# A change to a kernel

A Trainium2 kernel in raw Bass. Each change is traced through the code before it is run; then its result is given, and at the end why.

## The inputs

From the reference program:

~~~python
D_MODEL = 2048
BATCH = 1
SEQ = 256
DEPTH = 1
GDN_HEAD_DIM = 128
GDN_HEADS = D_MODEL // GDN_HEAD_DIM
GDN_WIDTH = GDN_HEADS * GDN_HEAD_DIM
CONV_K = 4
CHUNK = 64
SWA_HEAD_DIM = 64
SWA_Q_HEADS = D_MODEL // SWA_HEAD_DIM
SWA_KV_HEADS = SWA_Q_HEADS // 8
SWA_Q_WIDTH = SWA_Q_HEADS * SWA_HEAD_DIM
SWA_KV_WIDTH = SWA_KV_HEADS * SWA_HEAD_DIM
WINDOW = 128
N_BRANCH = 2
D_FF = 4 * D_MODEL
PROJ_SIZES = (3 * GDN_WIDTH, GDN_WIDTH, GDN_HEADS, GDN_HEADS, SWA_Q_WIDTH, SWA_KV_WIDTH, SWA_KV_WIDTH, N_BRANCH * D_MODEL)
D_IN = 3 * GDN_WIDTH + GDN_WIDTH + 2 * GDN_HEADS + SWA_Q_WIDTH + 2 * SWA_KV_WIDTH + N_BRANCH * D_MODEL
NORM_EPS = 1e-6
kernel_name = "hybrid_gdn_swa_gated_parallel_trunk"
_drawn_inputs = setup_inputs
def setup_inputs(seed: int = 0) -> dict:
    key = jax.random.key(seed)
    ks = jax.random.split(key, 16)
    f32 = jnp.float32
    nrm = lambda k, shape, scale: jax.random.normal(k, shape, f32) * scale
    dt = jnp.exp(jax.random.uniform(ks[5], (DEPTH, GDN_HEADS), f32, np.log(1e-3), np.log(1e-1)))
    return {
        "x": jax.random.normal(ks[0], (BATCH, SEQ, D_MODEL), f32),
        "norm1_g": 1.0 + nrm(ks[1], (DEPTH, D_MODEL), 0.02),
        "w_in": nrm(ks[2], (DEPTH, D_MODEL, D_IN), D_MODEL ** -0.5),
        "conv_w": nrm(ks[3], (DEPTH, CONV_K, 3 * GDN_WIDTH), CONV_K ** -0.5),
        "a_log": jnp.log(jax.random.uniform(ks[4], (DEPTH, GDN_HEADS), f32, 1.0, 16.0)),
        "dt_bias": dt + jnp.log(-jnp.expm1(-dt)),
        "gdn_norm_g": 1.0 + nrm(ks[6], (DEPTH, GDN_HEAD_DIM), 0.02),
        "attn_sinks": nrm(ks[7], (DEPTH, SWA_Q_HEADS), 0.5),
        "w_branch_gdn": nrm(ks[8], (DEPTH, GDN_WIDTH, D_MODEL), GDN_WIDTH ** -0.5),
        "w_branch_swa": nrm(ks[9], (DEPTH, SWA_Q_WIDTH, D_MODEL), SWA_Q_WIDTH ** -0.5),
        "w_out": nrm(ks[10], (DEPTH, D_MODEL, D_MODEL), D_MODEL ** -0.5),
        "norm2_g": 1.0 + nrm(ks[11], (DEPTH, D_MODEL), 0.02),
        "w_ff_up": nrm(ks[12], (DEPTH, D_MODEL, D_FF), D_MODEL ** -0.5),
        "w_ff_down": nrm(ks[13], (DEPTH, D_FF, D_MODEL), D_FF ** -0.5),
        "final_norm_g": 1.0 + nrm(ks[14], (D_MODEL,), 0.02),
    }
def setup_inputs(seed=0):
    import zlib
    import numpy as np
    out = dict(_drawn_inputs(seed))
    spreads = {}
    factors = {'norm1_g': 4.347,
     'gdn_norm_g': 8.0,
     'attn_sinks': 142.203,
     'norm2_g': 12.745,
     'final_norm_g': 21.416}
    for name, (base, spread) in spreads.items():
        noise = np.random.default_rng([zlib.crc32(name.encode()), seed]).standard_normal(out[name].shape)
        drawn = base * np.exp(spread * noise) if base else spread * noise
        out[name] = jnp.asarray(drawn.astype(out[name].dtype))
    for name, factor in factors.items():
        out[name] = (out[name] * factor).astype(out[name].dtype)
    return out
~~~

## The kernel

This version passes the check below. Parts that the changes do not touch are left out, as marked.

~~~python
from contextlib import ExitStack
import concourse.bass as bass
from concourse import mybir
import numpy as np
ALU = mybir.AluOpType
ACT = mybir.ActivationFunctionType
F32 = mybir.dt.float32
F32R = mybir.dt.float32r
AX_X = mybir.AxisListType.X
P = 128
T = 256
NT = T // P
D = 2048
KT = D // P
DFF = 4 * D
NB = 512
HG = 4
NG = 4
C = 64
NCH = T // C
U = NT * HG
HQ = 8
CK = 2
CPO = KT // CK
# ... lines 25 to 28 left out
LEVELS = 5
# ... lines 30 to 34 left out
FF_UP, FF_DOWN = 8, 4
CH_FF = OUT_FF * CPO
CH_HALF = FF_UP * CPO + FF_DOWN * 2 * CPO
N_CHUNKS = CH_FF + 2 * CH_HALF
G, BETA, BHALF, K_OUT, Q_OUT, K_DEC, DCOL, CHDEC0, CHDEC1 = range(9)
M_AT, M_X, M_U, M_V, M_B0, M_B1, M_KQ = range(7)
# ... lines 41 to 56 left out
DVE_TAPS = {ITEM_K: (-3, 0, 0), ITEM_Q: (8, 8, 16), ITEM_V: (31, 31, 31)}
DVE_SILU = {ITEM_K: 5, ITEM_Q: 16, ITEM_V: 33}
DVE_ROWS, DVE_NK, DVE_KQ, DVE_KK, DVE_EYE, DVE_KQM, DVE_NQ, DVE_VB, DVE_Z = 4, 7, 11, 14, 17, 19, 22, 35, 38
DVE_INV = (21, 21, 24, 31, 34)
DVE_RH, DVE_O, DVE_S = (37, 41, 49, 52), (38, 45, 49, 56), (38, 47, 52, None)
# ... lines 62 to 68 stand in the diff
            return where.enter_context(nc.sbuf_tensor(name, shape, dt))
        def sem(name):
            return ctx.enter_context(nc.semaphore(name))
        masks = sb("masks_sb", [P, 5 * P + 12 * C])
        colp = sb("colp_sb", [P, 48 * 4 + 2 * KT + 3])
# ... lines 74 to 88 left out
        with ExitStack() as mixers:
            og_hi = sb("og_hi", [P, KT, T], F32R, mixers)
            og_lo = sb("og_lo", [P, KT, T], F32R, mixers)
            with ExitStack() as gdn:
                rawg = sb("rawg", [P, 4, NT, NB], where=gdn)
                cT = sb("cT", [P, HG, T], where=gdn)
# ... lines 95 to 98 left out
                zs = sb("zs", [P, HG, T], where=gdn)
                mats = sb("mats", [P, 7, U, C], where=gdn)
                solve = sb("solve", [P, U, 2, C], where=gdn)
# ... lines 102 to 106 left out
            with ExitStack() as swa:
                os_hi = sb("os_hi", [P, KT, T], F32R, swa)
                os_lo = sb("os_lo", [P, KT, T], F32R, swa)
                gb = sb("gb", [P, NT, NB], where=swa)
                qfix = sb("qfix", [P, NT, NB], where=swa)
                qTs = sb("qTs", [P, 4, T], where=swa)
                kfix = sb("kfix", [P, T], where=swa)
                vfix = sb("vfix", [P, NT, C], where=swa)
                dist = sb("dist_sb", [P, 3 * P], where=swa)
# ... lines 116 to 122 stand in the diff
                lsum = sb("lsum", [P, HQ, 2], where=swa)
                esink = sb("esink", [P, HQ, 2], where=swa)
        with ExitStack() as mlp:
            act_hi = sb("act_hi", [P, 32, T], F32R, mlp)
            act_lo = sb("act_lo", [P, 32, T], F32R, mlp)
            rbuf = sb("rbuf", [P, 2, NT, NB], where=mlp)
            nat = sb("nat", [P, NT, D], where=mlp)
            fgain = sb("fgain_sb", [P, D], where=mlp)
        acc = ctx.enter_context(nc.psum_tensor("acc", [P, 2, NT, NB], F32))
        J = ctx.enter_context(nc.psum_tensor("J", [P, 4, NB], F32))
# ... lines 133 to 143 left out
        Q_SCALE, GATE_SCALE = 3, 4
        RH = mats[:, M_B0].rearrange("p u c -> p (u c)")
        VO = mats[:, M_V].rearrange("p u c -> p (u c)")
        qnT, vbT = (a[:].rearrange("p t n -> p (t n)").rearrange("p (h t) -> p h t", h=HG) for a in (qn, vb))
        zs2 = zs[:].rearrange("p h t -> p (h t)")
# ... lines 149 to 152 left out
        def halves():
            return [(slice(ck * C, ck * C + C), slice((1 - ck) * C, (2 - ck) * C)) for ck in range(2)]
        qn3, kn3, vb3 = (a[:].rearrange("p t (h e) -> p (t h) e", h=HG) for a in (qn, kn, vb))
        cT2 = cT[:].rearrange("p h t -> p (h t)")
        cTu = cT[:].rearrange("p h (t e) -> p (h t) e", t=NT)
        nat1 = rawg[:].rearrange("p a t n -> p (a t n)").rearrange("p (t d) -> p t d", t=NT)
        w_ba_sb = zs[:].rearrange("p h t -> p (h t)")[:, 0:512]
        ba = vb[:].rearrange("p t n -> p (t n)")
        baT = kn[0:32, 0, 0:T]
# ... lines 162 to 167 stand in the diff
        def wide(a, n):
            return a.unsqueeze(2).broadcast_to([a.shape[0], a.shape[1], n])
        def over(a, n):
            return a.unsqueeze(1).broadcast_to([a.shape[0], n, a.shape[1]])
        step_begun = sem("step_begun")
        ident_in, colp_in = sem("ident_in"), sem("colp_in")
        params_in, x_in, x_back, raw_in = sem("params_in"), [sem(f"x_in{i}") for i in range(4)], [sem(f"x_back{i}") for i in range(4)], [sem(f"raw_in{i}") for i in range(RING)]
        hi_ready, lo_ready, chunk_used = sem("hi_ready"), sem("lo_ready"), sem("chunk_used")
        ssq_x, sum_link, sum_ready, half_ready, r_x = (
            sem(n) for n in ("ssq_x", "sum_link", "sum_ready", "half_ready", "r_x"))
        turn_T, turn_hi, turn_lo = sem("turn_T"), sem("turn_hi"), sem("turn_lo")
        wba_ready, ba_done, baT_ready, ba_T, ba_link, ba_act = (
            sem(n) for n in ("wba_ready", "ba_done", "baT_ready", "ba_T", "ba_link", "ba_act"))
        g_ready, decay_done, sc_ready = sem("g_ready"), sem("decay_done"), sem("sc_ready")
        rawg_a, rawg_d, cw_ready, par_ready = sem("rawg_a"), sem("rawg_d"), sem("cw_ready"), sem("par_ready")
        front_T, conv_0, conv_tap, tanh_done, silu_done, back_T = (
            sem(n) for n in ("front_T", "conv_0", "conv_tap", "tanh_done", "silu_done", "back_T"))
        vb_done, nsq_done, nssq_done, nr_link, nr_done, norm_done = (
            sem(n) for n in ("vb_done", "nsq_done", "nssq_done", "nr_link", "nr_done", "norm_done"))
        qk_T, kq_a, kq_d = sem("qk_T"), sem("kq_a"), sem("kq_d")
        nq_done = sem("nq_done")
        rows_rhs, rows_done, arg_done, exp_done, mask_done = (
            sem(n) for n in ("rows_rhs", "rows_done", "arg_done", "exp_done", "mask_done"))
        kk_done, kqp_done, kqm_done, at_ready, x0_link, xu_link, u0_ready, bt_ready, vpass, vcopy, zpass, inv_done = (
            sem(n) for n in ("kk_done", "kqp_done", "kqm_done", "at_ready", "x0_link", "xu_link", "u0_ready", "bt_ready", "vpass", "vcopy", "zpass", "inv_done"))
        qt_done, qt_copied, kdec_done = sem("qt_done"), sem("qt_copied"), sem("kdec_done")
        s_ready, p1_done, rh_done, p2_done, vo_done, o_done, p3_done = (
            sem(n) for n in ("s_ready", "p1_done", "rh_done", "p2_done", "vo_done", "o_done", "p3_done"))
        osq_done, ossq_done, or_done, on_done, o_T, og_hi_done, og_lo_done = (
            sem(n) for n in ("osq_done", "ossq_done", "or_done", "on_done", "o_T", "og_hi_done", "og_lo_done"))
        kv_a, kv_d, kv_T, kT_done, sq_a, sq_d = (sem(n) for n in ("kv_a", "kv_d", "kv_T", "kT_done", "sq_a", "sq_d"))
        dist_in, qfix_done, fix_done, q_T, qT_a, qT_d = (
# ... lines 200 to 207 stand in the diff
        x_added, y_dve, y_act, y_out = sem("x_added"), sem("y_dve"), sem("y_act"), sem("y_out")
        half_used, half_added, nat_ready, nat_link = (sem(n) for n in ("half_used", "half_added", "nat_ready", "nat_link"))
        block = ctx.enter_context(nc.Block())
        @block.sync
        def _(sp):
# ... lines 213 to 237 left out
        def _(pe):
            mm, tr = nc.tensor.matmul, nc.tensor.transpose
# ... lines 240 to 245 left out
            def by_halves(c0, par, aT_hi, aT_lo, nch):
                for t in range(NT):
                    for c in range(nch - RING, nch):
                        if t == 0:
                            pe.wait_ge(lo_ready, c0 + (c + 1))
# ... lines 251 to 253 left out
            def output(c0, par, aT_hi, aT_lo, free, jobs=None, nch=CPO, h0=0, before=None, end=None, fine=None):
                for c in range(nch if end is None else end):
                    if before:
                        before(c)
                    pe.wait_ge(lo_ready, c0 + (c + 1))
                    if c == 0:
                        for s_free, v in free:
                            if not isinstance(v, int) or v > 0:
                                pe.wait_ge(s_free, v)
                    for k in range(CK):
                        for t in range(NT):
                            last = product(par, t, aT_hi, aT_lo, c, k, c == 0 and k == 0, c == nch - 1 and k == CK - 1)
                            if k == CK - 1 and t == NT - 1:
                                last.then_inc(chunk_used, 1)
                            if fine:
                                fine(NT * (h0 + c * CK + k) + t)
                        if jobs:
                            jobs(h0 + c * CK + k)
            def bank(k, i, src):
# ... lines 273 to 282 left out
            def turn_group(src, b0, sem_, dst_cols=None):
                for m in range(HG):
                    for t in range(NT):
                        ins = tr(J[:, b0 + m // 2, (m % 2) * T + t * P:(m % 2) * T + (t + 1) * P],
                                 src[:, t, m * P:(m + 1) * P], ident)
                ins.then_inc(sem_, 1)
            def k_step(s, g):
                if s == PE_FRONT[ITEM_K]:
# ... lines 291 to 293 left out
                    turn_group(rawg[:, ITEM_K], BANK[ITEM_K], front_T)
                if s == PE_BACK[ITEM_K]:
                    pe.wait_ge(silu_done, 4 * g + 1)
                    for t in range(NT):
# ... lines 298 to 310 stand in the diff
                    t, hd = divmod(u, HG)
                    for ck in range(2):
                        c = 2 * t + ck
                        kc = kq[:, hd, c * P + ck * C:c * P + ck * C + C]
                        oc = kq[:, hd, c * P + (1 - ck) * C:c * P + (1 - ck) * C + C] if other else kc
                        ins = mm(J[ck * C:ck * C + C, bank, u * C:(u + 1) * C], kc, oc, start=True, stop=True)
                ins.then_inc(done, 1)
            def gdn_step(s, g):
                k_step(s, g)
                if s == PE_ROWS:
# ... lines 321 to 323 left out
                    mm(J[:, 3], chunk_ones, mat(M_B1), start=True, stop=True).then_inc(rows_done, 1)
# ... lines 325 to 339 left out
                if s == PE_KQ:
                    pe.wait_ge(silu_done, 4 * g + 2)
                    inner(3, True, kqp_done)
                if s == PE_BACK[ITEM_Q]:
                    pe.wait_ge(kqm_done, g + 1)
# ... lines 345 to 353 left out
                if s == PE_BACK[ITEM_V]:
                    pe.wait_ge(silu_done, 4 * g + 3)
                    for t in range(NT):
                        for m in range(HG):
                            ins = tr(J[:, 2 + t, m * P:(m + 1) * P], cT[:, m, t * P:(t + 1) * P], ident)
                    ins.then_inc(back_T, 1)
                for lv in range(LEVELS):
                    if s == PE_INV_V[lv]:
                        pe.wait_ge(bt_ready, LEVELS * g + (lv + 1))
                        if lv:
                            pe.wait_ge(inv_done, LEVELS * g + lv)
# ... lines 365 to 382 stand in the diff
                    if s == PE_P1[c]:
                        pe.wait_ge(s_ready, NCH * g + (c + 1))
                        pe.wait_ge(silu_done, 4 * g + 2)
                        if c:
                            pe.wait_ge(o_done, NCH * g + (NCH + c))
                        for hd in range(HG):
                            ins = mm(J[:, 0, hd * P:(hd + 1) * P], kq[:, hd, c * P:(c + 1) * P], S[:, hd],
# ... lines 390 to 410 left out
            def swa_step(h, j):
                if h == 3:
                    pe.wait_ge(qfix_done, j + 1)
                    pe.wait_ge(fix_done, j + 1)
                    turn_group(qfix, 0, q_T)
                for i in range(PAIRS):
                    if h == PV[i]:
# ... lines 418 to 433 stand in the diff
                            for b in range(3):
                                ins = tr(J[:, 2 + pb, b * P:(b + 1) * P], prob[:, pb, b * P:(b + 1) * P], ident)
                        ins.then_inc(p_T, 1)
                for i in range(PAIRS):
                    if h == SCORE[i]:
# ... lines 439 to 442 left out
                        else:
                            pe.wait_ge(bias_done, PAIRS * j + i)
                        for pb in range(2):
                            r = slice(pb * C, pb * C + C)
# ... lines 447 to 455 stand in the diff
                    pe.wait_ge(wba_ready, 2)
                    for kt in range(KT):
                        w = slice(kt * 32, (kt + 1) * 32)
                        o = J[0:32, 1, 0:T]
                        mm(o, wba_hi[:, w], hT_hi[:, kt, :], start=(kt == 0), stop=False)
                        mm(o, wba_lo[:, w], hT_hi[:, kt, :], start=False, stop=False)
# ... lines 462 to 526 left out
            def mix1(j):
                c0 = j * (2 * CPO) + OUT_MIX1 * CPO
                output(c0, 1, hT_hi, hT_lo, [(gate_done, j)], lambda h: swa_step(h, j), h0=0)
                output(c0 + CPO, 0, og_hi, og_lo, [(sq_a, 4), (sq_d, 4), (merged, j)], lambda h: swa_step(h, j), h0=16)
            mix1(0)
            with pe.Fori(1, 4) as j:
                mix1(j)
            for j in range(4):
# ... lines 535 to 541 stand in the diff
                       turn_pair(2, i - 1, x_added, i) if i else turn_last(1, merged, 8),
                       before=turned_by(1) if i == 0 else None)
            def up_out(p, c0, prev, free, before=None, first=None):
                def job(h):
                    if first is not None:
# ... lines 547 to 553 left out
            for hf in range(2):
                c0, r0, x0 = CH_FF + hf * CH_HALF, FF_UP * hf, 4 + 4 * hf
# ... lines 556 to 577 left out
        def _(act):
            A = nc.scalar.activation
            def split(q, k):
# ... lines 581 to 586 left out
                A(w_hi[:, slot], raw[:, slot], ACT.Copy).then_inc(hi_ready, 1)
            def output(q0, jobs, epilogue, nch=CPO, h0=0, turned=None):
                for c in range(nch):
                    split(q0, c + AHEAD)
                    if turned is not None and c + 2 < CPO:
                        turn(turned, c + 2)
                    for k in range(CK):
                        if jobs:
                            jobs(h0 + c * CK + k)
                epilogue()
            def turn(k, i):
                dst = og_hi if k == 1 else hT_hi
                act.wait_ge(turn_T, 8 * k + i + 1)
                if k == 1:
                    A(dst[:, 2 * i:2 * i + 2, :], J[:, i % 4].rearrange("p (a t) -> p a t", a=2), ACT.Copy,
                      scale=0.5).then_inc(turn_hi, 1)
                    return
                for kk in range(2):
                    ins = A(dst[:, 2 * i + kk, :], J[:, i % 4, kk * T:(kk + 1) * T], ACT.Copy,
                            scale=gain_cols[k][:, 2 * i + kk:2 * i + kk + 1])
# ... lines 607 to 626 left out
            def conv(n, g, dst):
                act.wait_ge(front_T, 3 * g + (n + 1))
                for m in range(HG):
                    ins = A(dst[:, m], J[:, BANK[n] + m // 2, (m % 2) * T:(m % 2 + 1) * T], ACT.Copy,
                            scale=cwg[:, n, m, 3:4])
# ... lines 632 to 638 left out
            def k_step(h, g):
# ... lines 640 to 642 left out
                if h == ACT_TANH[ITEM_K]:
                    act.wait_ge(conv_tap, 9 * g + 3)
                    A(vbT, cT[:], ACT.Tanh, scale=0.5).then_inc(tanh_done, 1)
                if h == ACT_NSQ[ITEM_K]:
                    norm_squares(ITEM_K, g, kn3, 0)
            def gdn_step(h, g):
                k_step(h, g)
                if h == ACT_EXP:
# ... lines 651 to 653 left out
                    A(mat(M_B0), J[:, 3].rearrange("p (u c) -> p u c", u=U), ACT.Copy).then_inc(exp_done, 1)
# ... lines 655 to 661 left out
                if h == ACT_KQ:
                    act.wait_ge(qk_T, g + 1)
                    dst = kq[:, :, 0:T].rearrange("p h (a c) -> p h a c", a=4)[:, :, 0:4:3]
                    A(dst, J[:, 0].rearrange("p (h a c) -> p h a c", h=HG, a=2), ACT.Copy).then_inc(kq_a, 1)
                if h == ACT_TANH[ITEM_Q]:
                    act.wait_ge(conv_tap, 9 * g + 6)
                    A(vbT, qnT, ACT.Tanh, scale=0.5).then_inc(tanh_done, 1)
                if h == ACT_NSQ[ITEM_Q]:
                    norm_squares(ITEM_Q, g, qn3, 1)
                if h == ACT_CONV[ITEM_V]:
# ... lines 672 to 692 stand in the diff
                        act.wait_ge(p2_done, NCH * g + (c + 1))
                        A(VO, J[:, 1], ACT.Copy).then_inc(vo_done, 1)
                for t in range(NT):
                    if h == ACT_OSQ[t]:
                        act.wait_ge(qt_done, g + 1)
# ... lines 698 to 709 left out
            def swa_step(h, j):
                if h == 0:
                    act.wait_ge(sq_d, 4)
                    act.wait_ge(sq_a, 4)
                    A(qfix[:], xres[:, :, bass.ds(j * NB, NB)], ACT.Copy).then_inc(qfix_done, 1)
                if h == 3:
                    act.wait_ge(q_T, j + 1)
                    A(qTs[:, 0:2], J[:, 0].rearrange("p (a t) -> p a t", a=2), ACT.Copy).then_inc(qT_a, 1)
                for i in range(PAIRS):
                    if h == EXPS[i]:
                        act.wait_ge(negm_done, PAIRS * j + (i + 1))
                        if i:
                            act.wait_ge(p_T, PAIRS * j + i)
                        for pb in range(2):
                            s = 2 * i + pb
                            A(prob[:, pb, 0:P], sbuf_s[:, pb, 0:P], ACT.Exp, bias=negm[:, s, 0:1], accum_out=lsum[:, s, 0:1])
                            A(prob[:, pb, P:3 * P], sbuf_s[:, pb, P:3 * P], ACT.Exp, bias=negm[:, s, 1:2],
                              accum_out=lsum[:, s, 1:2])
                            ins = A(esink[:, s], negm[:, s], ACT.Exp, bias=slf[:, 1, s:s + 1])
                        ins.then_inc(exps_done, 1)
# ... lines 730 to 741 stand in the diff
            for k in range(AHEAD):
                split(0, k)
                if k < 2:
                    turn(0, k)
            tb, e, l, ea = ba[:, 64:96], ba[:, 128:160], ba[:, 160:192], ba[:, 192:224]
            ba3 = ba[:, 0:64].rearrange("p (t b h) -> p t b h", t=NT, b=2)
            def decay_step(h):
# ... lines 749 to 753 left out
                if h == 17:
                    act.wait_ge(params_in, 48)
                    A(wba_hi[:], w_ba_sb, ACT.Copy).then_inc(wba_ready, 1)
                if h == 22:
# ... lines 758 to 763 left out
                    A(e, e, ACT.Exp, scale=-1.0).then_inc(ba_act, 1)
# ... lines 765 to 780 left out
            def window(q0, jobs):
                for n in range(4):
                    def ops(n=n):
# ... lines 784 to 789 left out
                        else:
                            A(rawg[:, n, 0], acc[:, n % 2, 0], ACT.Copy, scale=row_scale(0, 0)).then_inc(rawg_a, 1)
# ... lines 792 to 811 left out
            for n in range(5):
                def ops(n=n):
                    if n == 0:
                        act.wait_ge(front_T, 3 * NG - 2)
                        A(kdup[:, 0].rearrange("p (k d c) -> p k d c", k=4, d=2),
                          acc[:, 0, 0, 0:T].rearrange("p (k c) -> p k c", k=4).unsqueeze(2).broadcast_to([P, 4, 2, C]), ACT.Copy,
                          scale=row_scale(0, 0))
                        A(vs[:, 0], acc[:, 0, 0, T:2 * T], ACT.Copy, scale=row_scale(0, 0)).then_inc(kv_a, 1)
                    else:
                        A(xres[:, 0, (n - 1) * NB:n * NB], acc[:, n % 2, 0], ACT.Copy,
                          scale=row_scale(Q_SCALE, 0)).then_inc(sq_a, 1)
                q = (OUT_SWA + n) * (CPO // RING)
                output(q, kv_step, read(q + CPO // RING, ops), h0=16 * n)
            def gate(par, k):
                def ops():
                    if not isinstance(k, int) or k > 0:
                        act.wait_ge(merged, k)
# ... lines 829 to 887 left out
            for t in range(NT):
# ... lines 889 to 892 left out
                A(nat[:, t, 2 * NB:3 * NB], nat[:, t, 2 * NB:3 * NB], ACT.Copy, scale=row_scale(2, t)).then_inc(y_act, 1)
        @block.vector
        def _(dve):
            V = nc.vector
            tt, ts, stt = V.tensor_tensor, V.tensor_scalar, V.scalar_tensor_tensor
            def split(q, k):
# ... lines 899 to 902 left out
                tt(w_lo[:, slot], raw[:, slot], w_hi[:, slot].bitcast(F32), ALU.subtract).then_inc(lo_ready, 1)
            def output(q0, jobs, epilogue, nch=CPO, h0=0, turned=None):
                for c in range(nch):
                    split(q0, c + AHEAD)
                    if turned is not None and c + 2 < CPO:
                        turn(turned, c + 2)
                    for k in range(CK):
                        if jobs:
                            jobs(h0 + c * CK + k)
                epilogue()
            def turn(k, i):
                hi, lo = (og_hi, og_lo) if k == 1 else (hT_hi, hT_lo)
# ... lines 915 to 931 left out
            def k_step(h, g):
                if h == DVE_CW:
                    V.tensor_copy(cwg[:], conv_w[:, :, bass.ds(g * HG, HG), :]).then_inc(cw_ready, 1)
# ... lines 935 to 937 left out
                if h == DVE_SILU[ITEM_K]:
                    dve.wait_ge(tanh_done, 4 * g + 1)
                    stt(out=cT[:], in0=vbT, scalar=1.0, in1=cT[:], op0=ALU.add, op1=ALU.mult).then_inc(silu_done, 1)
                if h == DVE_NK:
                    dve.wait_ge(nsq_done, 2 * g + 1)
                    ts(rg[:, 0], rg[:, 0], 1.0, 4 * EPS, ALU.mult, ALU.add).then_inc(nssq_done, 1)
            def gdn_step(h, g):
                if h == DVE_PAR:
                    dve.wait_ge(sc_ready, 1)
                    dve.wait_ge(ba_act, 6)
                    V.tensor_copy(scg[:].rearrange("p k t h -> p (k t) h"),
                                  sc[:].rearrange("p k t h -> p (k t) h")[:, :, bass.ds(g * HG, HG)]).then_inc(par_ready, 1)
                k_step(h, g)
                if h == DVE_ROWS:
                    dve.wait_ge(rows_done, g + 1)
                    tt(mat(M_V), J[:, 2].rearrange("p (u c) -> p u c", u=U), wide(scu(DCOL), C), ALU.subtract).then_inc(x0_link, 1)
                    dve.wait_ge(x0_link, g + 1)
                    ts(mat(M_X), mat(M_V), 0.0, None, ALU.min)
                    ts(mat(M_U), mat(M_V), 0.0, None, ALU.max).then_inc(arg_done, 1)
# ... lines 957 to 959 left out
                    V.tensor_copy(dst, J[:, 1].rearrange("p (h a c) -> p h a c", h=HG, a=2)).then_inc(kq_d, 1)
                if h == DVE_KK:
                    dve.wait_ge(kk_done, g + 1)
                    dve.wait_ge(mask_done, 6 * g + 6)
# ... lines 964 to 974 stand in the diff
                if h == DVE_SILU[ITEM_Q]:
                    dve.wait_ge(tanh_done, 4 * g + 2)
                    dst = kq[:].rearrange("p h (t e) -> p h t e", t=NT)[:, :, :, C:C + P]
                    src, th = (a.rearrange("p h (t e) -> p h t e", t=NT) for a in (qnT, vbT))
                    stt(out=dst, in0=th, scalar=1.0, in1=src, op0=ALU.add, op1=ALU.mult).then_inc(silu_done, 1)
                if h == DVE_KQM:
                    dve.wait_ge(kqp_done, g + 1)
                    dve.wait_ge(mask_done, 6 * g + 1)
                    tt(mat(M_KQ), J[:, 3].rearrange("p (u c) -> p u c", u=U), mat(M_KQ), ALU.mult).then_inc(kqm_done, 1)
                if h == DVE_NQ:
                    dve.wait_ge(nsq_done, 2 * g + 2)
                    f = 4 * EPS * P
                    for r, to in halves():
                        ins = ts(rg[to, 3], rg[r, 1], f, 4 * EPS * f, ALU.mult, ALU.add)
                    ins.then_inc(nq_done, 1)
                for s in (1, 2, 3):
                    if h == DVE_TAPS[ITEM_V][s - 1]:
# ... lines 992 to 998 stand in the diff
                        ins = tt(vb3[:, t * HG:(t + 1) * HG], J[:, 2 + t].rearrange("p (h e) -> p h e", h=HG),
                                 wide(scu(BHALF)[:, t * HG:(t + 1) * HG], P), ALU.mult)
                    ins.then_inc(vb_done, 1)
                if h == DVE_Z:
                    dve.wait_ge(tanh_done, 4 * g + 4)
                    stt(out=zs2, in0=zs2, scalar=1.0, in1=z_raw, op0=ALU.add, op1=ALU.mult).then_inc(silu_done, 1)
                for lv in range(LEVELS):
                    if h == DVE_INV[lv]:
                        dve.wait_ge(zpass, LEVELS * g + (lv + 1))
# ... lines 1008 to 1018 stand in the diff
                    t, ck = divmod(c, 2)
                    kr, qr = slice(ck * C, ck * C + C), slice((1 - ck) * C, (2 - ck) * C)
                    if h == DVE_RH[c]:
                        dve.wait_ge(p1_done, NCH * g + (c + 1))
# ... lines 1023 to 1043 left out
                if h == DVE_OSUM:
                    dve.wait_ge(osq_done, 2 * g + 2)
                    dve.wait_ge(nq_done, g + 1)
                    stt(out=rg[:, 2], in0=rg[:, 2], scalar=4.0 / P, in1=rg[:, 3], op0=ALU.mult, op1=ALU.add).then_inc(ossq_done, 1)
                if h == DVE_OSCALE:
                    dve.wait_ge(or_done, g + 1)
                    dve.wait_ge(silu_done, 4 * g + 4)
# ... lines 1051 to 1053 left out
                if h == DVE_OT:
                    dve.wait_ge(o_T, g + 1)
                    for b in range(2):
# ... lines 1057 to 1059 left out
                        hi, lo = (o[:, heads, :].rearrange("p h (t a c) -> p (h t) a c", t=NT, a=2) for o in (og_hi, og_lo))
# ... lines 1061 to 1064 left out
            def swa_step(h, j):
                if h == 0:
# ... lines 1067 to 1070 left out
                    V.tensor_copy(slf[:], rowp[:, 64:128].rearrange("p (a n) -> p a n", a=2)[:, :, bass.ds(j * HQ, HQ)]).then_inc(fix_done, 1)
# ... lines 1072 to 1074 left out
                for i in range(PAIRS):
                    pair = slice(2 * i, 2 * i + 2)
                    if h == SCORE[i]:
                        dve.wait_ge(score_done, PAIRS * j + (i + 1))
# ... lines 1079 to 1081 left out
                        else:
                            dve.wait_ge(exps_done, PAIRS * j + i)
# ... lines 1084 to 1086 left out
                        ins.then_inc(bias_done, 1)
                        dve.wait_ge(bias_done, PAIRS * j + (i + 1))
                        V.tensor_reduce(r3[:, pair], sbuf_s[:].rearrange("p s (a k) -> p s a k", a=3), AX_X, ALU.max).then_inc(max_link, 1)
                        dve.wait_ge(max_link, j * HQ + (2 * i + 1))
                        tt(r3[:, pair, 1:2], r3[:, pair, 1:2], r3[:, pair, 2:3], ALU.max).then_inc(max_link, 1)
                        dve.wait_ge(max_link, j * HQ + (2 * i + 2))
                        for n in (2 * i, 2 * i + 1):
                            ins = ts(negm[:, n], r3[:, n, 0:2], slf[:, 1, n:n + 1], -1.0, ALU.max, ALU.mult)
# ... lines 1095 to 1115 stand in the diff
                dve.wait_ge(sum_link, k + 1)
                ts(stat[:, 0:2], stat[:, 0:2], 1.0 / D, EPS, ALU.mult, ALU.add).then_inc(sum_ready, 1)
            def turn_last(k, then=None):
                def job(h):
                    if h == 4 or h == 6:
# ... lines 1121 to 1136 left out
            def decay_step(h):
                if h == 15:
                    row_sums(0)
                if h == 17:
                    dve.wait_ge(wba_ready, 1)
                    tt(wba_lo[:], w_ba_sb, wba_hi[:].bitcast(F32), ALU.subtract).then_inc(wba_ready, 1)
# ... lines 1143 to 1145 left out
                if h == 22:
# ... lines 1147 to 1151 left out
                    tt(a2.rearrange("p (t h) -> p t h", t=NT), ba3[:, :, 1], dt_bias.rearrange("p (t h) -> p t h", t=NT),
                       ALU.add).then_inc(ba_link, 1)
                    dve.wait_ge(ba_link, 2)
                    ts(mx, a2, 0.0, None, ALU.max).then_inc(ba_link, 1)
                    dve.wait_ge(ba_act, 4)
                    dve.wait_ge(ba_link, 3)
                    tt(mx, mx, l, ALU.add).then_inc(ba_link, 1)
                    dve.wait_ge(ba_link, 4)
                    stt(out=flat(G), in0=mx, scalar=-1.0, in1=ea, op0=ALU.mult, op1=ALU.mult).then_inc(g_ready, 1)
                    ts(flat(BETA), tb, 0.5, 0.5, ALU.mult, ALU.add)
                    ts(flat(BHALF), tb, 0.25, 0.25, ALU.mult, ALU.add).then_inc(ba_link, 1)
                    dve.wait_ge(g_ready, 1)
                    for ck in range(2):
                        ts(flat(CHDEC0 + ck), flat(G), chunk_sel[:, ck:ck + 1], None, ALU.mult).then_inc(g_ready, 1)
                if h == 32:
                    dve.wait_ge(ba_act, 5)
                    dve.wait_ge(ba_link, 5)
                    tt(flat(K_DEC), J[:, 1, 32:64], flat(DCOL), ALU.subtract).then_inc(ba_link, 1)
# ... lines 1170 to 1178 left out
            def window(q0, jobs):
                for n in range(4):
                    def ops(n=n):
# ... lines 1182 to 1187 left out
                        else:
                            ts(rawg[:, n, 1], acc[:, n % 2, 1], row_scale(0, 1), None, ALU.mult).then_inc(rawg_d, 1)
# ... lines 1190 to 1202 left out
            for n in range(5):
                def ops(n=n):
                    if n == 0:
# ... lines 1206 to 1209 left out
                        ts(vs[:, 1], acc[:, 0, 1, T:2 * T], row_scale(0, 1), None, ALU.mult).then_inc(kv_d, 1)
# ... lines 1211 to 1215 left out
            with dve.Fori(0, 4) as j:
                q = j * 4 + OUT_MIX1 * 2
                def merge():
# ... lines 1219 to 1223 left out
                    ins.then_inc(merged, 1)
                output(q, lambda h: swa_step(h, j), lambda: None, h0=0)
                output(q + 2, lambda h: swa_step(h, j), read(q + 4, merge), h0=16)
            for j in range(4):
                q = j * 4 + OUT_MIX2 * 2
                def merge(j=j):
# ... lines 1230 to 1235 left out
                    tt(dst, dst, gb[:], ALU.add).then_inc(merged, 1)
# ... lines 1237 to 1288 left out
            for t in range(NT):
                dve.wait_ge(half_used, t + 1)
                tt(xres[:, t, w3], xres[:, t, w3], acc[:, 1 - (FF_DOWN - 1) % 2, t], ALU.add).then_inc(half_added, 1)
# ... lines 1292 to 1304 left out
        def _(pool):
            tt, ts = nc.gpsimd.tensor_tensor, nc.gpsimd.tensor_scalar
# ... lines 1307 to 1362 left out
    same = (p[:, None] // C) == (p[None, :] // C)
# ... lines 1364 to 1369 left out
    for lv in range(LEVELS):
# ... lines 1371 to 1379 left out
def kernel(**inputs):
# ... lines 1381 to 1414 left out
    rows = [_np.tile(a["dt_bias"][0], 2), _np.tile(a["a_log"][0], 2), slopes, a["attn_sinks"][0]]
# ... lines 1416 to 1433 left out
~~~

## The check

Each version is built for the chip and then run in the instruction-level simulator with its race detector on. The run must end, and the outputs must be finite and agree with the reference within bounds. A version can fail by a data race, a semaphore race, a deadlock, NaN or inf, wrong values, a read of memory that it has not written, or a refusal by the build. The simulator fills memory that was never written with NaN and refuses most reads of bytes that still belong to an earlier tile. The race detector takes semaphore waits and drains, with what follows from them, as order. Queue order serves between TensorE's matmuls and transposes, except in the row-tile case below; on another engine it does not order a compute instruction's write after an earlier compute instruction's read, whatever the distance. It also counts as data races, when nothing orders them, two engines on one PSUM bank and 32-partition quadrant, reads included; two matmuls from different row tiles of one tiling mode into one bank and quadrant; and two Pool instructions in which different Q7 cores both read or both write the same 16 partitions, the cores being counted from each operand's start partition. A wait on an engine's compute instruction covers its earlier compute instructions. Most reads of SBUF or PSUM bytes last written under another tensor's name are refused, padding included.

## Change 1, to the kernel above

~~~diff
--- before.py
+++ after.py
@@ -62,7 +62,8 @@
 DVE_OSUM, DVE_OSCALE, DVE_OT = 59, 59, 63
 STEPS, HALVES = 64, 128
 PAIRS = HQ // 2
-SCORE, EXPS, PTURN, PV = (4, 10, 16, 22), (6, 12, 18, 24), (10, 16, 22, 27), (16, 22, 27, 30)
+SCORE, EXPS, PNORM = (4, 11, 17, 23), (6, 13, 19, 25), (9, 15, 21, 26)
+PTURN, PV = (11, 17, 23, 29), (17, 23, 29, 31)
 def hybrid_trunk(nc, x, weights, w_ba, colp_d, rowp_d, masks_d, dist_d, fgain_d, out):
     with ExitStack() as ctx:
         def sb(name, shape, dt=F32, where=ctx):
@@ -116,7 +117,6 @@
                 sbuf_s = sb("sbuf_s", [P, 2, 3 * P], where=swa)
                 prob = sb("prob", [P, 2, 3 * P], where=swa)
                 probT = sb("probT", [P, 2, 3 * P], where=swa)
-                oS = sb("oS", [P, NT, NB], where=swa)
                 slf = sb("slf", [P, 2, HQ], where=swa)
                 r3 = sb("r3", [P, HQ, 3], where=swa)
                 negm = sb("negm", [P, HQ, 2], where=swa)
@@ -162,6 +162,7 @@
         kdup = rawg[:, 0]
         def mat(i):
             return mats[:, i]
+        uq = zs2[:, 0:U * C].rearrange("p (u c) -> p u c", u=U)
         osq = [mat(i).rearrange("p (h a) c -> p h (a c)", h=HG) for i in (M_KQ, M_AT)]
         def scu(kind):
             return scg[:, kind].rearrange("p t h -> p (t h)")
@@ -200,8 +201,8 @@
             sem(n) for n in ("dist_in", "qfix_done", "fix_done", "q_T", "qT_a", "qT_d"))
         score_done, bias_done, max_link, negm_done, exps_done = (
             sem(n) for n in ("score_done", "bias_done", "max_link", "negm_done", "exps_done"))
-        p_T, pT_copied, pv_done, l_link, oS_done = (sem(n) for n in ("p_T", "pT_copied", "pv_done", "l_link", "oS_done"))
-        oS_T, os_hi_done, os_lo_done = sem("oS_T"), sem("os_hi_done"), sem("os_lo_done")
+        p_T, pT_copied, pv_done, l_link, prob_done = (sem(n) for n in ("p_T", "pT_copied", "pv_done", "l_link", "prob_done"))
+        os_hi_done, os_lo_done = sem("os_hi_done"), sem("os_lo_done")
         gate_done, merged, merge_link = sem("gate_done"), sem("merged"), sem("merge_link")
         relu_done, relu_sq, up_T, act_hi_done, act_lo_done = (
             sem(n) for n in ("relu_done", "relu_sq", "up_T", "act_hi_done", "act_lo_done"))
@@ -298,13 +299,34 @@
                         for m in range(HG):
                             ins = tr(J[:, t, m * P:(m + 1) * P], cT[:, m, t * P:(t + 1) * P], ident)
                     ins.then_inc(back_T, 1)
-            def per_chunk(bank, lhs, rhs, done):
-                for u in range(U):
+            def rows(half):
+                return slice(half * C, half * C + C)
+            def spread(even, odd, lhs, rhs, done):
+                for a in range(U // 2):
+                    for b, bank in enumerate((even, odd)):
+                        for ck in range(2):
+                            r, to = rows(ck), rows(ck ^ b)
+                            ins = mm(J[to, bank, a * C:(a + 1) * C], lhs[r, 2 * a + b], rhs[r, 2 * a + b],
+                                     start=True, stop=True)
+                ins.then_inc(done, 1)
+            def both(done):
+                def x_part(u, ck):
+                    r, at = rows(ck), rows(ck ^ (u % 2))
+                    return mm(J[r, 1, u * C:(u + 1) * C], uq[at, u], mats[at, M_V, u], start=True, stop=True)
+                def u_part(u, ck):
+                    at = rows(ck ^ (u % 2))
+                    return mm(J[at, 0, u * C:(u + 1) * C], mats[at, M_V, u], uq[at, u], start=True, stop=True)
+                for a in range(U // 2):
                     for ck in range(2):
-                        r = slice(ck * C, ck * C + C)
-                        ins = mm(J[r, bank, u * C:(u + 1) * C], lhs[r, u], rhs[r, u], start=True, stop=True)
-                if done is not None:
-                    ins.then_inc(done, 1)
+                        x_part(2 * a + 1, ck)
+                    for ck in range(2):
+                        u_part(2 * a, ck)
+                for a in range(U // 2):
+                    for ck in range(2):
+                        x_part(2 * a, ck)
+                    for ck in range(2):
+                        ins = u_part(2 * a + 1, ck)
+                ins.then_inc(done, 1)
             def inner(bank, other, done):
                 pe.sem_inc(step_begun, 1)
                 for u in range(U):
@@ -365,18 +387,17 @@
                         else:
                             pe.wait_ge(u0_ready, g + 1)
                         pe.sem_inc(step_begun, 1)
-                        per_chunk(0, mat(M_B0 + lv % 2), mat(M_X), vpass)
+                        spread(0, 1, mat(M_B0 + lv % 2), mat(M_X), vpass)
                     if s == PE_INV_U[lv]:
                         pe.wait_ge(vcopy, LEVELS * g + (lv + 1))
                         pe.sem_inc(step_begun, 1)
-                        per_chunk(1, mat(M_U), mat(M_V), None)
-                        per_chunk(0, mat(M_V), mat(M_U), zpass)
+                        both(zpass)
                 if s == PE_QT:
                     pe.wait_ge(inv_done, LEVELS * (g + 1))
                     pe.wait_ge(vb_done, g + 1)
                     pe.wait_ge(kqm_done, g + 1)
                     pe.sem_inc(step_begun, 1)
-                    per_chunk(3, mat(M_X), mat(M_KQ), qt_done)
+                    spread(3, 2, mat(M_X), mat(M_KQ), qt_done)
                 for c in range(NCH):
                     t, ck = divmod(c, 2)
                     kr = slice(ck * C, ck * C + C)
@@ -418,16 +439,16 @@
                         pe.wait_ge(pT_copied, PAIRS * j + (i + 1))
                         pe.wait_ge(bias_done, PAIRS * j + min(i + 2, PAIRS))
                         if i:
-                            pe.wait_ge(oS_done, PAIRS * j + i)
-                        for pb in range(2):
-                            o = J[:, pb, 3 * P:4 * P]
-                            mm(o[:, 0:C], probT[:, pb, 0:P], vfix[:, 0], start=True, stop=True)
-                            mm(o[:, C:P], probT[:, pb, P:2 * P], vfix[:, 0], start=True, stop=False)
-                            ins = mm(o[:, C:P], probT[:, pb, 2 * P:3 * P], vfix[:, 1], start=False, stop=True)
+                            pe.wait_ge(os_lo_done, PAIRS * j + i)
+                        for t in range(NT):
+                            for s in range(t + 1):
+                                for pb in range(2):
+                                    ins = mm(J[pb * C:(pb + 1) * C, t, 3 * P:4 * P], vfix[:, s],
+                                             probT[:, pb, (t + s) * P:(t + s + 1) * P], start=(s == 0), stop=(s == t))
                         ins.then_inc(pv_done, 1)
                 for i in range(PAIRS):
                     if h == PTURN[i]:
-                        pe.wait_ge(exps_done, PAIRS * j + (i + 1))
+                        pe.wait_ge(prob_done, PAIRS * j + (i + 1))
                         if i:
                             pe.wait_ge(pT_copied, PAIRS * j + i)
                         for pb in range(2):
@@ -447,9 +468,6 @@
                             mm(J[:, pb, 0:P], qTs[r, i, 0:P], kfix[r, 0:P], start=True, stop=True)
                             ins = mm(J[:, pb, P:3 * P], qTs[r, i, P:T], kfix[r, 0:T], start=True, stop=True)
                         ins.then_inc(score_done, 1)
-                if h == 31:
-                    pe.wait_ge(oS_done, PAIRS * (j + 1))
-                    turn_group(oS, 0, oS_T)
             def decay_step(h):
                 if h == 19:
                     pe.wait_ge(params_in, 48)
@@ -535,7 +553,7 @@
                 c0 = j * (2 * CPO) + OUT_MIX2 * CPO
                 output(c0, 1, hT_hi, hT_lo, [(gate_done, j + 4)],
                        turn_pair(1, j - 1, merged, 4 + j) if j else None)
-                output(c0 + CPO, 0, os_hi, os_lo, [(merged, j + 4), (os_lo_done, 4)])
+                output(c0 + CPO, 0, os_hi, os_lo, [(merged, j + 4), (os_lo_done, 4 * PAIRS)])
             for i in range(4):
                 free = [(gate_done, 8)] if i == 0 else [(merged, 8)] if i == 1 else [(x_added, i - 1)]
                 output((OUT_WO + i) * CPO, 1 - i % 2, og_hi, og_lo, free,
@@ -672,21 +690,25 @@
                     conv(ITEM_V, g, cT)
                 if h == ACT_TANH[ITEM_V]:
                     act.wait_ge(conv_tap, 9 * g + 9)
-                    A(zs[:], cT[:], ACT.Tanh, scale=0.5).then_inc(tanh_done, 1)
+                    A(vbT, cT[:], ACT.Tanh, scale=0.5).then_inc(tanh_done, 1)
                 for lv in range(LEVELS):
                     if h == ACT_INV[lv]:
                         act.wait_ge(vpass, LEVELS * g + (lv + 1))
-                        A(mat(M_V), J[:, 0].rearrange("p (u c) -> p u c", u=U), ACT.Copy).then_inc(vcopy, 1)
+                        A(mat(M_V).rearrange("p (a b) c -> p b a c", b=2),
+                          J[:, 0:2, 0:U * C // 2].rearrange("p b (a c) -> p b a c", c=C), ACT.Copy).then_inc(vcopy, 1)
                 if h == ACT_Z:
                     act.wait_ge(silu_done, 4 * g + 3)
+                    act.wait_ge(inv_done, LEVELS * (g + 1))
                     act.wait_ge(rawg_a, 4 * g + 4)
                     act.wait_ge(rawg_d, 4 * g + 4)
                     A(zs2, z_raw, ACT.Tanh, scale=0.5).then_inc(tanh_done, 1)
                 if h == ACT_QT:
                     act.wait_ge(qt_done, g + 1)
-                    for ck in range(2):
-                        r = slice(ck * C, ck * C + C)
-                        ins = A(solve[r, :, 1 - ck], J[r, 3].rearrange("p (u c) -> p u c", u=U), ACT.Copy)
+                    for b, bank in enumerate((3, 2)):
+                        for ck in range(2):
+                            r, at = halves()[ck][0], halves()[ck ^ b][0]
+                            ins = A(solve[r, b::2, 1 - ck], J[at, bank, 0:U * C // 2].rearrange("p (a c) -> p a c", c=C),
+                                    ACT.Copy)
                     ins.then_inc(qt_copied, 1)
                 for c in range(NCH):
                     if h == ACT_VO[c]:
@@ -730,12 +752,15 @@
                 for i in range(PAIRS):
                     if h == PTURN[i]:
                         act.wait_ge(p_T, PAIRS * j + (i + 1))
+                        if i or not isinstance(j, int):
+                            act.wait_ge(pv_done, PAIRS * j + i)
                         A(probT[:], J[:, 2:4, 0:3 * P], ACT.Copy).then_inc(pT_copied, 1)
-                if h == 31:
-                    act.wait_ge(oS_T, j + 1)
-                    for b in range(2):
-                        ins = A(os_hi[:, bass.ds(j * 4 + 2 * b, 2), :], J[:, b].rearrange("p (a t) -> p a t", a=2), ACT.Copy)
-                    ins.then_inc(os_hi_done, 1)
+                for i in range(PAIRS):
+                    if h == PV[i]:
+                        act.wait_ge(pv_done, PAIRS * j + (i + 1))
+                        act.wait_ge(bias_done, PAIRS * j + min(i + 3, PAIRS))
+                        A(os_hi[:, bass.ds(PAIRS * j + i, 1), :].rearrange("p a (t q) -> p (a t) q", t=NT),
+                          J[:, 0:2, 3 * P:4 * P], ACT.Copy).then_inc(os_hi_done, 1)
             act.dma_start(masks[:, 0:P], masks_d[:, 0:P]).then_inc(ident_in, 16)
             act.dma_start(colp[:], colp_d).then_inc(colp_in, 16)
             act.wait_ge(colp_in, 16)
@@ -964,11 +989,14 @@
                     kk = J[:, 0].rearrange("p (u c) -> p u c", u=U)
                     tt(mat(M_AT), kk, mat(M_B1), ALU.mult).then_inc(at_ready, 1)
                     tt(mat(M_X), kk, mat(M_V), ALU.mult)
-                    tt(mat(M_U), kk, mat(M_U), ALU.mult).then_inc(xu_link, 1)
+                    tt(uq[:, 0::2], kk[:, 0::2], mats[:, M_U, 0::2], ALU.mult)
+                    for r, to in halves():
+                        ins = tt(uq[to, 1::2], kk[r, 1::2], mats[r, M_U, 1::2], ALU.mult)
+                    ins.then_inc(xu_link, 1)
                 if h == DVE_EYE:
                     dve.wait_ge(xu_link, g + 1)
                     tt(mat(M_X), mat(M_X), over(eye64, U), ALU.add)
-                    tt(mat(M_U), mat(M_U), over(eye64, U), ALU.add).then_inc(u0_ready, 1)
+                    tt(uq, uq, over(eye64, U), ALU.add).then_inc(u0_ready, 1)
                 for s in (1, 2, 3):
                     if h == DVE_TAPS[ITEM_Q][s - 1]:
                         tap(ITEM_Q, s, g, qnT)
@@ -992,7 +1020,7 @@
                         tap(ITEM_V, s, g, cT)
                 if h == DVE_SILU[ITEM_V]:
                     dve.wait_ge(tanh_done, 4 * g + 3)
-                    stt(out=cT[:], in0=zs[:], scalar=1.0, in1=cT[:], op0=ALU.add, op1=ALU.mult).then_inc(silu_done, 1)
+                    stt(out=cT[:], in0=vbT, scalar=1.0, in1=cT[:], op0=ALU.add, op1=ALU.mult).then_inc(silu_done, 1)
                 if h == DVE_VB:
                     dve.wait_ge(back_T, 3 * g + 3)
                     for t in range(NT):
@@ -1008,11 +1036,12 @@
                         tt(mat(M_X), mat(M_X), J[:, 1].rearrange("p (u c) -> p u c", u=U), ALU.subtract)
                         z = J[:, 0].rearrange("p (u c) -> p u c", u=U)
                         if lv < LEVELS - 1:
-                            tt(mat(M_U), mat(M_U), z, ALU.subtract).then_inc(inv_done, 1)
+                            tt(uq, uq, z, ALU.subtract).then_inc(inv_done, 1)
                             continue
-                        for ck in range(2):
-                            r = slice(ck * C, ck * C + C)
-                            ins = tt(solve[r, :, ck], mats[r, M_U], z[r], ALU.subtract)
+                        for b in range(2):
+                            for ck in range(2):
+                                r, at = halves()[ck][0], halves()[ck ^ b][0]
+                                ins = tt(solve[r, b::2, ck], uq[at, b::2], z[at, b::2], ALU.subtract)
                         ins.then_inc(inv_done, 1)
                         V.memset(S[:], 0.0).then_inc(s_ready, 1)
                 for c in range(NCH):
@@ -1095,21 +1124,21 @@
                         ins.then_inc(negm_done, 1)
                 for i in range(PAIRS):
                     pair = slice(2 * i, 2 * i + 2)
-                    if h == PV[i]:
-                        dve.wait_ge(pv_done, PAIRS * j + (i + 1))
+                    if h == PNORM[i]:
+                        dve.wait_ge(exps_done, PAIRS * j + (i + 1))
                         tt(lsum[:, pair], lsum[:, pair], esink[:, pair], ALU.add).then_inc(l_link, 1)
                         dve.wait_ge(l_link, j * HQ + (2 * i + 1))
                         V.reciprocal(lsum[:, pair], lsum[:, pair]).then_inc(l_link, 1)
                         dve.wait_ge(l_link, j * HQ + (2 * i + 2))
-                        tt(oS[:, :, 2 * i * C:(2 * i + 2) * C].rearrange("p t (s c) -> p s t c", s=2),
-                           J[:, 0:2, 3 * P:4 * P].rearrange("p s (t c) -> p s t c", t=NT),
-                           lsum[:, pair].unsqueeze(3).broadcast_to([P, 2, NT, C]), ALU.mult).then_inc(oS_done, 1)
-                if h == 31:
-                    dve.wait_ge(os_hi_done, j + 1)
-                    for b in range(2):
-                        ins = tt(os_lo[:, bass.ds(j * 4 + 2 * b, 2), :], J[:, b].rearrange("p (a t) -> p a t", a=2),
-                                 os_hi[:, bass.ds(j * 4 + 2 * b, 2), :].bitcast(F32), ALU.subtract)
-                    ins.then_inc(os_lo_done, 1)
+                        for pb in range(2):
+                            for t, keys in ((0, slice(0, P)), (1, slice(P, 3 * P))):
+                                ins = ts(prob[:, pb, keys], prob[:, pb, keys], lsum[:, 2 * i + pb, t:t + 1], None, ALU.mult)
+                        ins.then_inc(prob_done, 1)
+                    if h == PV[i]:
+                        dve.wait_ge(os_hi_done, PAIRS * j + (i + 1))
+                        hi, lo = (o[:, bass.ds(PAIRS * j + i, 1), :].rearrange("p a (t q) -> p (a t) q", t=NT)
+                                  for o in (os_hi, os_lo))
+                        tt(lo, J[:, 0:2, 3 * P:4 * P], hi.bitcast(F32), ALU.subtract).then_inc(os_lo_done, 1)
             def row_sums(k):
                 dve.wait_ge(ssq_x, 4 * k + 8)
                 V.tensor_reduce(stat[:, 0:2], part[:], AX_X, ALU.add).then_inc(sum_link, 1)
~~~

### Trace

1. The hunks, in order.
- Schedule: SCORE (4,11,17,23), EXPS (6,13,19,25), new PNORM (9,15,21,26), PTURN (11,17,23,29), PV (17,23,29,31).
- `oS` dropped; `uq` is a new [P,8,64] view on the first 512 columns of `zs`.
- `oS_done` and `oS_T` go; `prob_done` comes.
- PE: `per_chunk` becomes `spread` (banks 0/1, then 3/2) and `both` (banks 1 and 0).
- PE PV: outputs `J[pb*C.., t, 3P:4P]`, waits `os_lo_done`; PTURN waits `prob_done`; the h == 31 turn goes; the mix2 wait becomes 16.
- ACT: V tanh into `vbT`; the M_V copy reads banks 0:2; ACT_Z waits `inv_done`; QT reads banks 3 and 2; new `pv_done` wait; `os_hi` copied per pair.
- DVE: `uq` replaces M_U in KK, EYE and INV; the V silu reads `vbT`; `prob` normalised in place; `os_lo` per pair.

2. Layout of `spread`. For u = 2a+b the result lands at rows `ck ^ b`, bank b, columns a*64. The ACT copy maps bank b, block a to M_V[2a+b], so odd u is half-swapped. DVE writes `uq[to, 1::2]` swapped as well. `x_part` reads rows `at` and writes rows `r` (unswapped, as M_X); `u_part` reads and writes `at` (swapped, as `uq`). The final `solve[r, b::2, ck]` and the QT copy read `ck ^ b` and undo the swap. `eye64` is added to both halves alike. The indices agree.

3. Row tiles in `spread`. The Trainium skill, "PSUM — Partial Sum Buffer", states that two TensorE writes from different row tiles of one tiling mode into one bank and quadrant, with no synchronization between them, collide. Even bank: row tile 0 writes partitions 0-63, row tile 1 writes 64-127. Odd bank: tile 0 writes 64-127, tile 1 writes 0-63. Each bank half has one row tile per call. Across calls, `vcopy`, `inv_done` and the waits at PE_QT stand between.

4. Row tiles in `both`. Does one bank half see two row tiles? `u_part` writes `J[at, 0]` from rows `at`: bank 0 is clean. `x_part` writes `J[r, 1]` from rows `at = ck ^ (u % 2)`. First loop, u = 1,3,5,7, ck = 0: partitions 0-63 of bank 1 from row tile 64-127. Second loop, u = 0,2,4,6, ck = 0: the same partitions and bank from row tile 0-63. All are 64x64 tiles of one mode. The last odd write (u = 7) and the first even write (u = 0) have only `u_part(6, 0)` and `u_part(6, 1)` between them, and no wait or drain. Those two use both row tiles, but queue order does not count across row tiles. This is a bank conflict on bank 1, in group 0, level 0, independent of timing.

5. `uq` on `zs`: who used these bytes last? In g = 0 it is `w_ba_sb`, read by ACT and DVE at decay step 17; DVE_KK waits `kk_done`, from PE instructions after `pe.wait_ge(wba_ready, 2)`, which covers both readers. In later groups the last reader is the OSCALE step on DVE (lines left out), so the order is not shown. The name is still `zs`. `uq` is fully written at DVE_KK: even u by one op, odd u by two half ops. ACT_Z overwrites `zs2` after `inv_done` reaches 5(g+1), carried by the last `solve` op, which covers all DVE reads and, through `zpass`, the PE reads. The value of ACT_Z is left out, so a cycle with the last ACT_INV cannot be tested.

6. DVE operand legality. `tt(uq[to], kk[r], mats[r])` has one PSUM input and one SBUF input, so the rule on two SBUF inputs in different quadrants does not apply. `uq[at]` with `z[at]` is likewise one of each. The in-place `ts` on `prob` takes its pointer scalar from partition 0, as its input does.

7. V tanh into `vbT`. The earlier reader is the Q silu at DVE h = 16; ACT waits `conv_tap` 9g+9, raised by DVE taps at h = 31, which covers it. DVE_VB (35) then overwrites `vb3` after the V silu read: it waits `back_T` 3g+3, which PE raises after `silu_done` 4g+3. Closed by those two waits.

8. QT now takes bank 2. The DVE read of banks 2 and 3 at DVE_VB is covered by `pe.wait_ge(vb_done, g + 1)`. The next PE write into bank 2 is in left-out lines. In the inverse, `spread` now writes bank 1 at level 0: earlier ACT use of bank 1 is in left-out lines; later levels wait `inv_done`.

9. SWA counts. `prob_done`, `os_hi_done`, `os_lo_done` each rise 4 per j, 16 in all, matching `4 * PAIRS`. `l_link` rises 2 per pair, as before. PE h = 11: transposes 0 wait `prob_done` 1 (DVE h = 9), then score 1. PE h = 17: PV0 waits `pT_copied` 1 and `bias_done` 2. ACT h = 17: PTURN1 waits `p_T` 2 and `pv_done` 1, then PV0 waits `bias_done` 3, which DVE raises at h = 17 in SCORE2 before its own wait on `os_hi_done`. DVE's wait `exps_done` 2 came at ACT h = 13. h = 29: PV2, then PTURN3; h = 31: PV3 waits `os_lo_done` 3. No cycle among printed lines.

10. Banks 0 and 1 in SWA. PV0 follows the DVE bias read 1 (`bias_done` 2). PE then issues score 2 into the same banks at h = 17, waiting `bias_done` 2. ACT's read of `J[:, 0:2, 3P:4P]` waits `bias_done` 3, so it follows score 2 and its bias read; DVE's `lo` follows `os_hi_done`. Score 3 at h = 23 comes after PV1, which waits `os_lo_done` 1. Ordered. Score 2 with pb = 1 uses rows 64-127 into bank 1, while PV0 wrote bank 1 with all 128 rows just before; that is another tiling mode, outside the stated rule.

11. PV accumulation. t = 1: pb 0 and pb 1 each start in their own quadrants, so neither clears the other's written bits. `probT` blocks 1 and 2 pair with `vfix` 0 and 1. The output is [2 heads x 64, 128 queries], the layout of `os_hi[:, 4j+i]`.

12. `prob` and `lsum`. EXPS i waits `p_T` i, after `prob_done` i, so the DVE scaling precedes the overwrite. For i = 0 and j > 0, ACT has already waited `p_T` 4j at h = 29. `sbuf_s` stays covered by the `exps_done` wait.

13. Removed waits. The h == 31 turn took with it PE's wait on `oS_done`. The next trip's `turn_group(qfix, 0, q_T)` writes banks 0 and 1 after `fix_done` j+1, raised by DVE after its last `lo` read, which followed ACT's read. Closed.

14. Weighing. Indices, counts and SWA ordering hold on the printed lines. The one fault is step 4: bank 1 in `both` receives writes from both row tiles in each partition half with only queue order between them. It arises at the first inverse level of group 0, before any SWA code. The doubt is whether the two intervening matmuls count as order; the stated rule gives them no such role. The forecast is a data race.

Verdict before the run: it fails with a data race (chance of passing: 36 in 100).

### Result

The version failed with a data race.

~~~text
PsumBankConflict: PSUM bank conflict (core 0): PE WRITE(J) and the earlier PE WRITE(J) both use PSUM bank 5, partitions 0-31, and nothing orders them: the earlier instruction is PE instruction #715 and engine PE is only synchronized with PE instructions through #693. PSUM collision: two Tensor Engine matmuls from different row tiles (stationary operands at SBUF partitions 64 and 0, tiling mode 64x64) write the same PSUM bank quadrant (partitions 0-63 and 0-63) without ordering. The PE array runs different row tiles of one tiling mode concurrently; on trn2 this is NRT error 1004 (PSUM_COLLISION) at 4 or more fp32 columns per matmul and silently wrong sums at 1-2 columns.
Prior Instruction I-1085 :  PE Matmult out=[dt.float32@J_set+960:[[2048, 64], [1, 64]]] in=[dt.float32@mats_set+231360:[[3584, 64], [1, 64]], dt.float32@zs_set+65984:[[1024, 64], [1, 64]]] start_tensor_calc=True stop_tensor_calc=True tile_size=(64, 64) tile_position=(64, 0) 
Current Instruction I-1089 :  PE Matmult out=[dt.float32@J_set+512:[[2048, 64], [1, 64]]] in=[dt.float32@mats_set+1536:[[3584, 64], [1, 64]], dt.float32@zs_set:[[1024, 64], [1, 64]]] start_tensor_calc=True stop_tensor_calc=True tile_size=(64, 64) tile_position=(0, 0) 
~~~

## Trying a fix

Step 4 found it. Prior J+960 is `x_part(7, 0)`, row tile 64; current J+512 is `x_part(0, 0)`, row tile 0. Both write J's bank 1, the message's bank 5, on partitions 0-63. A semaphore wait between the loops in `both` must separate them.

~~~diff
--- before.py
+++ after.py
@@ -187,5 +187,5 @@
             sem(n) for n in ("vb_done", "nsq_done", "nssq_done", "nr_link", "nr_done", "norm_done"))
         qk_T, kq_a, kq_d = sem("qk_T"), sem("kq_a"), sem("kq_d")
-        nq_done = sem("nq_done")
+        nq_done, xodd_done = sem("nq_done"), sem("xodd_done")
         rows_rhs, rows_done, arg_done, exp_done, mask_done = (
             sem(n) for n in ("rows_rhs", "rows_done", "arg_done", "exp_done", "mask_done"))
@@ -310,5 +310,5 @@
                                      start=True, stop=True)
                 ins.then_inc(done, 1)
-            def both(done):
+            def both(done, n):
                 def x_part(u, ck):
                     r, at = rows(ck), rows(ck ^ (u % 2))
@@ -321,5 +321,7 @@
                         x_part(2 * a + 1, ck)
                     for ck in range(2):
-                        u_part(2 * a, ck)
+                        ins = u_part(2 * a, ck)
+                ins.then_inc(xodd_done, 1)
+                pe.wait_ge(xodd_done, n)
                 for a in range(U // 2):
                     for ck in range(2):
@@ -392,5 +394,5 @@
                         pe.wait_ge(vcopy, LEVELS * g + (lv + 1))
                         pe.sem_inc(step_begun, 1)
-                        both(zpass)
+                        both(zpass, LEVELS * g + (lv + 1))
                 if s == PE_QT:
                     pe.wait_ge(inv_done, LEVELS * (g + 1))
~~~

The increment rides on `u_part(6, 1)`, after every odd `x_part`, so the wait orders both bank halves before the even ones. One increment per level gives `LEVELS * g + (lv + 1)`, and the wait depends only on issued PE work, so it adds no deadlock. Bank 0 keeps one row tile per half. The remaining risk is a fault hidden so far: the `ACT_Z` wait, bank 2 in later groups, or the new SWA schedule. Chance of passing: 70 in 100.

The patched version passed the check.

The pass confirms that the wait ends the bank conflict and that no second fault stops the check; the patched version was not run on a chip. It cures the fault and keeps the whole change. It orders the second loop of `both` behind the first. The increment on `u_part(6, 1)` is slightly later than needed, since `x_part(7, 1)` is the last odd write, and the odd `u_part` calls, which write bank 0, also stand behind the wait.

## Why change 1 failed

The rule is stated in the message and in the Trainium skill, "PSUM — Partial Sum Buffer": matmuls from different row tiles of one tiling mode need synchronization between them when they write one bank and quadrant.

Before the change, `per_chunk` used the same `r` for operands and output, so each bank half saw one row tile.

The skill gives error 1004 on trn2 for such colliding writes at 4 or more fp32 columns per matmul (64 here); whether these two overlap on a chip, with three matmuls between them, was not run.

The trace in hindsight. Step 4 decided it, with the right bank, partitions, row tiles and u values.

Step 14 is inexact in "the two intervening matmuls". The colliding pair has three between: `x_part(7, 1)`, `u_part(6, 0)` and `u_part(6, 1)` (I-1085 to I-1089). Step 4's two were counted from `x_part(7, 1)`, which writes partitions 64-127.

The message settles step 14's doubt: intervening matmuls give no order. It does not name the group or level; group 0, level 0 is likely.

Steps 5 (the OSCALE read, the value of ACT_Z) and 8 (next users of the banks) rested on left-out lines. The patched version alters only `both`, its call and the new semaphore `xodd_done`, and it passed, so the check found no fault there with the wait in place.

To carry over. When a change moves the partitions that row-tiled matmuls read, or the bank or partitions that they write, list for each PSUM bank and quadrant the row tile of every matmul that writes it. Wherever the row tile changes within one tiling mode, look for a wait or a drain that puts the later matmul after the earlier one's completion; other matmuls queued between them are not order.
